# A change to a kernel

A Trainium2 kernel in Tile. Each change is traced through the code before it is run; then its result is given, and at the end why.

## The inputs

From the reference program:

~~~python
D_MODEL = 1024
BATCH = 1
SEQ = 256
DEPTH = 2
HEAD_DIM = 64
MIX_WIDTH = D_MODEL
N_MIXERS = 4
GROUP_WIDTH = MIX_WIDTH // N_MIXERS
DIL_HEADS = GROUP_WIDTH // HEAD_DIM
DIL_PATTERNS = ((128, 1), (512, 4), (2048, 16))
DIL_MAX_WIN = 2048
Q_BLOCK = 128
NSA_HEADS = GROUP_WIDTH // HEAD_DIM
NSA_CMP_LEN = 32
NSA_CMP_STRIDE = 16
NSA_CMP_HIDDEN = 256
NSA_SEL_LEN = 64
NSA_TOPN = 16
NSA_WIN = 512
NSA_BRANCHES = 3
FORCE_BONUS = 1.0e4
GLA_HEADS = 4
GLA_DV = GROUP_WIDTH // GLA_HEADS
GLA_DK = GLA_DV // 2
GLA_RANK = 16
GLA_TAU = 16.0
GLA_CHUNK = 16
S5_GROUP = 16
S5_GROUPS = GROUP_WIDTH // S5_GROUP
S5_STATE = 64
D_FF = 2752
N_EXPERTS = 8
TOP_K = 2
D_FF_EXPERT = 3584
N_SOFTMAX_HEADS = DIL_HEADS + NSA_HEADS
EPS = 1e-6
NEG_INF = -1e30
PROJ_WIDTH = sum(w for _, w in PROJ_LAYOUT)
kernel_name = "hybrid_parallel_mixer_block"
~~~

The reference program's inputs, by name, type and shape:

~~~text
x: float32 [1, 256, 1024]
norm1_g: float32 [2, 1024]
w_in: float32 [2, 1024, 2460]
dil_qk_g: float32 [2, 2, 64]
nsa_qk_g: float32 [2, 4, 64]
nsa_cmp_pos: float32 [2, 2, 32, 64]
nsa_cmp_w1: float32 [2, 2, 2048, 256]
nsa_cmp_w2: float32 [2, 2, 256, 64]
gla_wa2: float32 [2, 16, 128]
gla_ba: float32 [2, 128]
gla_norm_g: float32 [2, 64]
s5_a_re: float32 [2, 16, 64]
s5_a_im: float32 [2, 16, 64]
s5_b_re: float32 [2, 16, 64, 16]
s5_b_im: float32 [2, 16, 64, 16]
s5_c_re: float32 [2, 16, 16, 64]
s5_c_im: float32 [2, 16, 16, 64]
s5_d: float32 [2, 256]
s5_log_dt: float32 [2, 16]
s5_glu_w: float32 [2, 256, 256]
s5_glu_b: float32 [2, 256]
out_norm_g: float32 [2, 1024]
w_out: float32 [2, 1024, 1024]
norm2_g: float32 [2, 1024]
ffn_w_gate: float32 [1, 1024, 2752]
ffn_w_up: float32 [1, 1024, 2752]
ffn_w_down: float32 [1, 2752, 1024]
moe_router_w: float32 [1, 1024, 8]
moe_router_b: float32 [1, 8]
moe_w_gate: float32 [1, 8, 1024, 3584]
moe_w_up: float32 [1, 8, 1024, 3584]
moe_w_down: float32 [1, 8, 3584, 1024]
~~~

## The kernel

This version passes the check below. Parts that the changes do not touch are left out, as marked.

~~~python
import math
from contextlib import ExitStack
import numpy as np
import concourse.bass as bass
import concourse.tile as tile
from concourse import mybir
F32 = mybir.dt.float32
F32R = mybir.dt.float32r
I32 = mybir.dt.int32
AF = mybir.ActivationFunctionType
ALU = mybir.AluOpType
AX = mybir.AxisListType
E = mybir.EngineType
P = 128
# ... lines 15 to 20 left out
NE = 8
# ... lines 22 to 35 left out
TWO_PI = 2.0 * math.pi
PI_A = 6.28125
PI_B = 0.0019350051879882812
# ... lines 39 to 42 left out
PI_C = TWO_PI - PI_A - PI_B
# ... lines 44 to 57 left out
PARW = _o
CST = {}
_o = 0
for _n, _w in (("id", 128), ("o256", 128), ("b64", 128), ("sl", 32), ("hm", 4), ("h2", 2), ("du", 256)):
    CST[_n] = (_o, _w)
    _o += _w
CSTW = _o
# ... lines 65 to 70 stand in the diff
CA = {"bd": (0, 1024), "bn": (1024, 1024), "cb": (2048, 128), "cv": (2176, 128)}
CAW = 2304
def _constants():
    c = np.zeros((P, CSTW), np.float32)
    def put(n, v):
        o, w = CST[n]
        c[:, o:o + w] = np.asarray(v, np.float32).reshape(P, w)
# ... lines 78 to 82 left out
    put("sl", (p[:, None] % 32 == np.arange(32)[None, :] % 16) & (np.arange(32)[None, :] % 16 < 15)
# ... lines 84 to 113 left out
    mult = (d <= 128).astype(np.float64) + (d % 4 == 0) + (d % 16 == 0)
# ... lines 115 to 120 left out
    sl = (2.0 ** (-2.0 * np.arange(4) - 1))[None, None, :, None]
    dist = tt - (cc * 16 + 31)
    val = (dist >= 0) & (cc < 15) & (sl > 0)
    a[:, 0:1024] = bd.reshape(P, -1)
    a[:, 1024:2048] = bn.reshape(P, -1)
    a[:, 2048:2176] = np.where(val, -sl * dist, NEGB).reshape(P, -1)
    a[:, 2176:2304] = val.reshape(P, -1)
    return c, g, a, cm
def _layout(inp):
# ... lines 130 to 135 left out
    def put(n, l, v, rows=slice(None)):
# ... lines 137 to 140 left out
    for l in range(L):
# ... lines 142 to 157 left out
        put("wa2", l, f["gla_wa2"][l], slice(0, 16))
        put("wa2", l, f["gla_ba"][l][None], slice(64, 65))
# ... lines 160 to 181 left out
    def cols(l, *names):
        out = []
        for n in names:
            if isinstance(n, int):
                out.append(np.zeros((D, n), np.float32))
            else:
                o, w = OFF[n]
                out.append(f["w_in"][l][:, o:o + w])
# ... lines 190 to 213 left out
    for g in range(FFG):
        a, b = 256 * g, min(256 * g + 256, D_FF)
        for i, k in enumerate(("ffn_w_gate", "ffn_w_up")):
# ... lines 217 to 225 left out
    moe = np.empty((NE, 7, 6, P, 2048), np.float32)
    for i, k in enumerate(("moe_w_gate", "moe_w_up")):
        w = f[k][0].reshape(NE, 2, 4, P, 7, 512)
        moe[:, :, 2 * i:2 * i + 2] = w.transpose(0, 4, 1, 3, 2, 5).reshape(NE, 7, 2, P, 2048)
    w = f["moe_w_down"][0].reshape(NE, 7, 2, 2, P, D)
    moe[:, :, 4:6] = w.transpose(0, 1, 2, 4, 3, 5).reshape(NE, 7, 2, P, 2048)
# ... lines 232 to 235 left out
class Build:
# ... lines 237 to 244 left out
    def mm(self, out, lhsT, rhs, start, stop):
        self.nc.tensor.matmul(out, lhsT, rhs, start=start, stop=stop, skip_group_check=True)
    def weights(self, cx, name, ring, hl, keep=0):
        self.ring, self.nhl, self.iraw, self.ihl, self.keep = ring, hl, 0, 0, keep
        if ring.strip("w"):
            self.wx = cx.enter_context(self.tc.tile_pool(name=name, bufs=1, side="right", reuse_waits="tile"))
    def load(self, src, cuts=1, halves=2):
# ... lines 252 to 254 left out
        for c in range(cuts):
            s = slice(2048 // cuts * c, 2048 // cuts * (c + 1))
            s = slice(s.start, min(s.stop, 1024 * halves))
# ... lines 258 to 262 left out
    def split(self, raw, g=None, tail=None, start=1, key=None, place=None):
        out = []
        for j, r in enumerate(raw):
            eng = g[j] if type(g) is tuple else g
            if key is not None and LO[self.l][2 * key + j] == "g":
                eng = self.nc.gpsimd
            if place and j == 0:
                hi, lo = place
                r = r.rearrange("p (a b) -> p a b", a=8)
            else:
                i = self.ihl % (HL + self.nhl)
                self.ihl += 1
                pool, n = (self.wx, self.nhl) if i < self.nhl else (self.wp, HL)
                hi = pool.tile([P, 1024], F32R, name="whi", tag="whi", bufs=n)
                lo = pool.tile([P, 1024], F32R, name="wlo", tag="wlo", bufs=n)
            self.last_hi = self.nc.scalar.activation(hi, r, AF.Copy).ins
            def sub(lo=lo, r=r, hi=hi, eng=eng or self.nc.vector):
                self.last_lo = eng.tensor_sub(lo, r, hi.bitcast(F32)).ins
            if tail is not None and j >= start:
                tail.append(sub)
            else:
                sub()
            out.append((hi, lo))
        return out
# ... lines 287 to 294 left out
    def rsqrt(self, pool, out, in_, scale, tag):
        nc = self.nc
        nc.scalar.activation(out, in_, AF.Ln, bias=self.eps, scale=scale)
        nc.scalar.activation(out, out, AF.Exp, scale=-0.5)
    def run(self):
        tc, nc, a = self.tc, self.nc, self.a
        with ExitStack() as ctx:
# ... lines 302 to 304 left out
            self.id = cp.tile([P, P], F32, name="id")
# ... lines 306 to 309 left out
            with tc.tile_pool(name="tabp", bufs=1, reuse_waits="tile") as self.tabp:
                s5p = self.tabp.tile([P, 72], F32, name="s5p")
                nc.scalar.dma_start(s5p, a["s5p"])
                for T in range(2):
                    for h in range(2):
                        c = slice(512 * h, 512 * h + 512)
# ... lines 316 to 352 left out
    def reduce_(self, pool, x, n, inv, parts):
        g = self.nc.vector
        k, r, t = (pool.tile([P, n], F32, name=f"rd{i}", tag=f"rd{i}") for i in range(3))
        g.tensor_scalar(k, x, inv, MAGIC, op0=ALU.mult, op1=ALU.add)
        g.tensor_scalar(k, k, -MAGIC, None, op0=ALU.add)
# ... lines 358 to 362 left out
    def exp_acc(self, out, in_, pool, n, coef):
# ... lines 364 to 369 left out
        g.tensor_scalar(k, k, 127.0, 8388608.0, op0=ALU.add, op1=ALU.mult)
        g.tensor_copy(ti, k)
        g.tensor_mul(out, q[:, 0], ti.bitcast(F32))
    def s5_setup(self, s5p):
# ... lines 374 to 380 left out
        with tc.tile_pool(name="s5t", bufs=1, side="right") as sp:
# ... lines 382 to 392 left out
            _, r = self.reduce_(sp, th, n, 1.0 / TWO_PI, (PI_A, PI_B, PI_C))
# ... lines 394 to 398 left out
            g.tensor_scalar(c, c, 1.0, None, op0=ALU.add)
# ... lines 400 to 402 left out
            g.tensor_scalar(c, m1, -2.0, 1.0, op0=ALU.mult, op1=ALU.add)
# ... lines 404 to 406 left out
            g.tensor_scalar(m1, m1, -0.5, 1.5, op0=ALU.mult, op1=ALU.add)
# ... lines 408 to 411 left out
            g.tensor_scalar(k, k, -1.0, None, op0=ALU.add)
# ... lines 413 to 422 left out
    def s5_tables(self, l, pool):
# ... lines 424 to 443 left out
        for m in range(8):
            for i in range(6, 8):
# ... lines 446 to 448 left out
                nc.scalar.activation(t[:, :, :w], tab[:, :, m, 0:w], AF.Copy, scale=sn)
                v.scalar_tensor_tensor(tab[:, 0, m, w:2 * w], tab[:, 0, m, 0:w], cs, t[:, 1, :w],
                                       op0=ALU.mult, op1=ALU.subtract)
                v.scalar_tensor_tensor(tab[:, 1, m, w:2 * w], tab[:, 1, m, 0:w], cs, t[:, 0, :w],
                                       op0=ALU.mult, op1=ALU.add)
        return tab
    def norm_T(self, pool, gain, hi, lo, tags, first=None):
# ... lines 456 to 460 left out
        half = [slice(512 * h, 512 * h + 512) for h in range(2)]
        with self.tc.manual_schedule(engines={E.Activation, E.DVE}):
            self.norm_body(gain, hi, lo, tags, ss, eb, rs, xn, half, first)
    def norm_body(self, gain, hi, lo, tags, ss, eb, rs, xn, half, first):
        nc, v = self.nc, self.nc.vector
        if first:
            q = self.x[:, 1, half[0]]
            v.tensor_tensor_reduce(xn[:, 1, half[0]], q, q, 1.0, 0.0, op0=ALU.mult, op1=ALU.add, accum_out=ss[:, 1, 0:1])
        for T in range(2):
            c = slice(T, T + 1)
            for h in range(2):
                if not (first and T and h == 0):
                    nc.scalar.activation(xn[:, T, half[h]], self.x[:, T, half[h]], AF.Square,
                                         accum_out=ss[:, T, h:h + 1])
                if h == 0:
                    nc.scalar.activation(eb[:, c], ss[:, T, 0:1], AF.Identity, bias=self.eps, scale=1.0 / D)
            nc.scalar.activation(rs[:, c], ss[:, T, 1:2], AF.Ln, bias=eb[:, c], scale=1.0 / D)
            nc.scalar.activation(rs[:, c], rs[:, c], AF.Exp, scale=-0.5)
            for h in range(2):
                v.tensor_scalar(xn[:, T, half[h]], self.x[:, T, half[h]], rs[:, c], None, op0=ALU.mult)
        tail = []
        if first:
            self.pre = self.split(first, tail=tail, key=0)
        for kp in range(4):
# ... lines 485 to 488 left out
                    nc.tensor.transpose(ps[:, j, T, :], xn[:, T, k * P:(k + 1) * P], self.cst_("id"))
            blocks = [(2 * kp + j, ps[:, j].rearrange("p a b -> p (a b)")) for j in range(2)]
            for k, src in blocks:
                i1 = nc.scalar.activation(hi[:, k, :], src, AF.Copy, scale=gain[:, k:k + 1])
# ... lines 493 to 497 left out
        self.last = (i1.ins, self.last_lo if first else i2.ins)
    def after(self):
        cx = ExitStack()
# ... lines 501 to 505 left out
        for _ in range(n):
            self.mm(t, w, x, True, True)
    def layer(self, l):
        tc, nc, a = self.tc, self.nc, self.a
        with ExitStack() as lx:
            self.weights(lx, f"wl{l}", "w" * RAW, 0)
            hp = lx.enter_context(tc.tile_pool(name=f"hp{l}", bufs=2, reuse_waits="tile"))
# ... lines 513 to 519 left out
    def ps(self, tag, shape, name):
        return self.pp.tile(shape, F32, name=name, tag=tag, bufs=self.psb[tag])
    def groups_T(self, hT, groups, tail=False):
        hi, lo = hT
# ... lines 524 to 547 left out
    def mixers(self, l, hp, lp):
        tc, nc, a = self.tc, self.nc, self.a
        self.l = l
        hi = hp.tile([P, 8, S], F32R, name="hhi", tag="hT")
        lo = hp.tile([P, 8, S], F32R, name="hlo", tag="hT")
# ... lines 553 to 563 left out
        self.hT = (hi, lo)
        with ExitStack() as mx:
            ap, sp, gp = (mx.enter_context(tc.tile_pool(name=f"{n}{l}", bufs=1, reuse_waits="tile"))
# ... lines 567 to 587 left out
    def wout(self, l, m):
        ws = [c for c in ORDER[l] if c in "0123"]
        W = self.split(self.load(self.a["wout"][l, m]), key=10 + m)
        first, last = m == int(ws[0]), m == int(ws[-1])
        for T in range(2):
# ... lines 593 to 614 left out
    def p_kc(self):
# ... lines 616 to 624 left out
        pc = self.ps("a", [P, 2, S], "w_cmp")
# ... lines 626 to 668 left out
    def p_gv(self):
        nc, r, lp, win = self.nc, self.r, self.lp, self.a["win"][self.l]
        hi, lo = self.hT
# ... lines 672 to 685 left out
        for T in range(2):
            nc.scalar.activation(gv[:, T], pv[T], AF.Copy)
        yield
    def p_gr(self):
        nc, r, gp, win = self.nc, self.r, self.gp, self.a["win"][self.l]
        hi, lo = self.hT
# ... lines 692 to 709 left out
        for T in range(2):
            nc.scalar.activation(sq[:, T], y[:, T], AF.Square, accum_out=ss[:, T:T + 1])
        self.rsqrt(ap, rs, ss, 1.0 / S, "xr")
        for T in range(2):
# ... lines 714 to 717 left out
                nc.tensor.transpose(t[:, k, T], y[:, T, k * P:k * P + P], self.cst_("id"))
# ... lines 719 to 745 left out
        nc.scalar.activation(out, out, AF.Exp, scale=-1.0)
# ... lines 747 to 830 left out
    def m_gla(self):
# ... lines 832 to 844 left out
        for T in range(2):
# ... lines 846 to 857 left out
        for T in range(2):
# ... lines 859 to 862 left out
        for T in range(2):
            g.tensor_mul(ST[:, T], idb, ds[:, T, :, None].to_broadcast([P, 4, P]))
        yield
        for lp in range(4):
# ... lines 867 to 871 left out
            nc.scalar.activation(E, L.rearrange("p a b c -> p a (b c)"), AF.Exp, scale=1.0 / 16)
            K = gp.tile([P, 2, S], F32, name="gK")
            v.tensor_mul(K, E, gk[:, None, :].to_broadcast([P, 2, S]))
            for j in range(2):
# ... lines 876 to 894 left out
                else:
                    self.mm(sc.rearrange("p (h t) -> p h t", h=4), K[:, j, 0:P], Q, True, True)
                    nc.scalar.activation(SX, sc.rearrange("p (h t) -> p h t", h=4), AF.Copy)
# ... lines 898 to 905 left out
        for h in range(4):
            hh = slice(64 * h, 64 * h + 64)
            self.mm(op[:, h], ST[:, 0, h], gv[:, 0, hh], True, True)
            self.mm(op[:, 4 + h], ST[:, 1, h], gv[:, 1, hh], True, False)
            self.mm(op[:, 4 + h], SX[:, h], gv[:, 0, hh], False, True)
# ... lines 911 to 913 left out
        v.tensor_reduce(ss, sq, axis=AX.X, op=ALU.add)
# ... lines 915 to 934 left out
    def softmax_seg(self, out, ps, bias, nm, den):
        nc = self.nc
        nc.vector.tensor_tensor_reduce(out, ps, bias, -0.125, 3.0e38, op0=ALU.add, op1=ALU.min, accum_out=nm)
        nc.scalar.activation(out, out, AF.Exp, bias=nm, scale=-1.0, accum_out=den)
    def m_dil(self):
# ... lines 940 to 969 left out
        pt = ap.tile([P, 4, P], F32, name="pt", bufs=2)
        nc.scalar.activation(pt, t, AF.Copy)
        for h in range(4):
            c = slice(256 + 64 * h, 256 + 64 * h + 64)
            self.mm(op[:, h], pt[:, h], gv[:, 0, c], True, True)
        yield
        for tl in range(2):
# ... lines 977 to 985 left out
            pt = ap.tile([P, 2, 2, P], F32, name="pt", bufs=2)
            nc.scalar.activation(pt, t, AF.Copy)
            for pr in range(2):
                h = 2 * tl + pr
                c = slice(256 + 64 * h, 256 + 64 * h + 64)
                for k in range(2):
                    self.mm(op[:, 4 + h], pt[:, pr, k], gv[:, k, c], k == 0, k == 1)
# ... lines 993 to 1001 left out
    def m_nsa(self):
# ... lines 1003 to 1015 left out
        nc.scalar.activation(nvT, nk[:, 1], AF.Copy)
# ... lines 1017 to 1021 left out
        for T in range(2):
            nc.tensor.transpose(t[:, T], nvT[:, T * P:T * P + P], idn)
        nc.scalar.activation(nv, t, AF.Copy)
# ... lines 1025 to 1035 left out
        for tl in range(2):
# ... lines 1037 to 1045 left out
            pt = ap.tile([P, 2, 2, P], F32, name="pt", bufs=2)
            nc.scalar.activation(pt, t, AF.Copy)
            for pr in range(2):
                for br in range(2):
                    self.mm(op[:, 4 * tl + 2 * pr + br], pt[:, pr, br], nv[:, 0, 64 * br:64 * br + 64], True, True)
            yield
        nc.scalar.activation(osb[:, 0], op, AF.Copy)
        op = self.ps("o", [P, 8, 64], "no1")
        for h in range(4):
# ... lines 1055 to 1064 left out
            pt = ap.tile([P, 2, 2, P], F32, name="pt", bufs=2)
            nc.scalar.activation(pt, t, AF.Copy)
            for br in range(2):
                for k in range(2):
                    self.mm(op[:, 2 * h + br], pt[:, br, k], nv[:, k, 64 * br:64 * br + 64], k == 0, k == 1)
            if h < 3:
                yield
        nc.scalar.activation(osb[:, 1], op, AF.Copy)
        yield
    def m_cmp(self):
# ... lines 1075 to 1079 left out
        for j in range(2):
            raws = [self.load(self.a["cw1"][self.l, i, j]) for i in range(2)]
            for jj in range(4):
                for i in range(2):
                    for e in range(2):
                        q = 2 * i + e
                        J = 2 * jj + e
                        self.mm(hid[32 * q:32 * q + 32], blk[:, i, 8 * j + J, :],
                                raws[i][J // 4][:, 256 * (J % 4):256 * (J % 4) + 256], j == 0 and jj == 0, j == 1 and jj == 3)
        hr = ap.tile([P, S], F32, name="chr", tag="nkn")
        nc.scalar.activation(hr, hid, AF.Copy)
        hp = self.ps("t", [P, 2, 32], "chT")
        for k in range(2):
            self.mm(hp[:, k], hr[:, k * P:k * P + P], self.cst_("sl"), True, True)
        hT = ap.tile([P, 2, 32], F32, name="chT")
# ... lines 1095 to 1097 left out
        self.gelu(hT, hy, [P, 2, 32])
        hV = ap.tile([P, 2, 4, 32], F32, name="chV")
        g.memset(hV, 0.0)
        g.tensor_copy(hV[:, :, :, 0:16], hT[:, :, None, 16:32].to_broadcast([P, 2, 4, 16]))
# ... lines 1102 to 1104 left out
        for k in range(2):
            self.mm(kc, w2k[:, k], hT[:, k, 0:16], k == 0, k == 1)
# ... lines 1107 to 1130 left out
        for T in range(2):
            nc.tensor.transpose(gt[:, T, 0:12], ag[32:44, T * P:T * P + P], idn[32:44, 32:44])
        ga = ap.tile([P, 2, 12], F32, name="nga")
        nc.scalar.activation(ga, gt[:, :, 0:12], AF.Exp, scale=-1.0)
        v.tensor_scalar(ga, ga, 1.0, 1e37, op0=ALU.add, op1=ALU.min)
# ... lines 1136 to 1138 left out
        for T in range(2):
# ... lines 1140 to 1143 left out
        v.scalar_tensor_tensor(cp, csv, 0.125, cb, op0=ALU.mult, op1=ALU.add)
        cm = ap.tile([P, 8], F32, name="ncm")
        v.tensor_reduce(cm, cp, axis=AX.X, op=ALU.max)
        v.tensor_sub(cp, cp, cm[:, :, None].to_broadcast([P, 8, 16]))
        nc.scalar.activation(cp, cp, AF.Exp)
        v.tensor_reduce(cm, cp, axis=AX.X, op=ALU.add)
# ... lines 1150 to 1156 left out
        for T in range(2):
# ... lines 1158 to 1161 left out
        for T in range(2):
            self.mm(oc[:, T], cpt[:, T], vb.rearrange("p h d -> p (h d)"), True, True)
        y = self.sp.tile([P, 2, S], F32, name="ny", tag="s5cc")
        nc.scalar.activation(y, oc, AF.Copy)
# ... lines 1166 to 1182 left out
    def ffn(self, l):
        tc, nc, a = self.tc, self.nc, self.a
        v = nc.vector
        with ExitStack() as cx:
            fp = cx.enter_context(tc.tile_pool(name="fp", bufs=2, reuse_waits="tile"))
            self.weights(cx, "fw", "w" * RAW + "x" * 3, 2)
            self.ihl = 1
            self.psb = {"w": 4, "y": 4}
            self.pp = cx.enter_context(tc.tile_pool(name="fpp", bufs=1, space=bass.MemoryType.PSUM, reuse_waits="tile"))
            hi = fp.tile([P, 8, S], F32R, name="fhi", bufs=1)
            lo = fp.tile([P, 8, S], F32R, name="flo", bufs=1)
            pre = self.split(self.load(a["ffn"][0, 0]))
            with tc.tile_pool(name="fnp", bufs=1, reuse_waits="tile") as npool:
                self.norm_T(npool, self.gn[:, 2 * l + 1], hi, lo, "yyyy")
            hT = (hi, lo)
            y = [[self.ps("y", [P, 512], f"fy{T}{h}") for h in range(2)] for T in range(2)]
            def gateup(g):
                with self.after():
                    Wg = self.split(self.load(a["ffn"][g, 0])) if g else pre
                    Wu = self.split(self.load(a["ffn"][g, 1], 1, 2 if g < FFG - 1 else 1))
                hs = []
                ps = [self.ps("w", [P, 2, S], "fgu") for _ in range(2)]
                if g == 0:
                    for i, W in enumerate((Wg, Wu)):
                        self.groups_T(hT, [(W[j], ps[j][:, i], True) for j in range(2)])
                for j in range(2):
                    p = ps[j]
                    if g:
                        for i, W in enumerate((Wg, Wu)):
                            if j < len(W):
                                self.groups_T(hT, [(W[j], p[:, i], True)])
                    n = P if j < len(Wu) else P // 2
                    s = fp.tile([P, S], F32, name="fs")[:n]
                    self.silu = nc.scalar.activation(s, p[:n, 0], AF.Silu).ins
                    v.tensor_mul(s, s, p[:, 1] if n == P else p[n:, 0])
                    hh = fp.tile([P, S], F32R, name="fhh", bufs=4)[:n]
                    hl = fp.tile([P, S], F32R, name="fhl", bufs=4)[:n]
                    nc.scalar.activation(hh, s, AF.Copy)
                    v.tensor_sub(hl, s, hh.bitcast(F32))
                    hs.append((hh, hl))
                return hs
            def down(g, hs):
                W = self.split(self.load(a["ffn"][g, 2]))
                tiles = [(j, T) for j in range(2) for T in range(2)]
                if g == FFG - 1:
                    tiles.sort(key=lambda q: q[1])
                for j, T in tiles:
                    hh, hl = hs[j]
                    wh, wl = (w[:hh.shape[0]] for w in W[j])
                    s = slice(T * P, T * P + P)
                    for h in range(2):
                        c = slice(512 * h, 512 * h + 512)
                        f, e = g == 0 and j == 0, g == FFG - 1 and j == 1
                        self.mm(y[T][h], hh[:, s], wh[:, c], f, False)
                        self.mm(y[T][h], hh[:, s], wl[:, c], False, False)
                        self.mm(y[T][h], hl[:, s], wh[:, c], False, e)
            pend = None
            for g in range(FFG):
                cur = gateup(g)
                if pend:
                    down(g - 1, pend)
# ... lines 1244 to 1247 left out
            down(FFG - 1, pend)
            for T in range(2):
                for h in range(2):
                    c = slice(512 * h, 512 * h + 512)
                    v.tensor_add(self.x[:, T, c], self.x[:, T, c], y[T][h])
            self.dump(f"xf{l}", self.x)
    def route(self, mo, then):
# ... lines 1255 to 1259 left out
        self.g2 = g2 = self.gn[:, 3]
# ... lines 1261 to 1268 left out
        self.order = mo.tile([P, 8], I32, name="rorder")
        self.cw2 = self.kp.tile([P, 2, 8], F32, name="cw2")
        self.ovf = self.kp.tile([P, 1], I32, name="ovf")
        lg, rank, sel = (M([2, 8], n) for n in ("rlgs", "rrank", "rsel"))
        ii, tm = (M([2, 2, 8], n) for n in ("ri", "rtm"))
        ss, rs = M([2], "rss"), M([2], "rrs")
        with tc.tile_pool(name="rt", bufs=1, reuse_waits="tile") as rp:
            rwg = rp.tile([P, 8, 8], F32, name="rwg")
# ... lines 1277 to 1283 stand in the diff
            def turned(T):
                for k in range(8):
                    nc.tensor.transpose(ps[T][k // 4][:, k % 4], self.x[:, T, k * P:k * P + P], idn)
                nc.scalar.activation(xT[:, 0:4, T], ps[T][0], AF.Copy)
                v.tensor_copy(xT[:, 4:8, T], ps[T][1])
            then(0, (g, v), None)
            square(0)
# ... lines 1291 to 1299 left out
            for T in range(2):
                v.tensor_scalar(xn[:, T], self.x[:, T], rs[:, T:T + 1], None, op0=ALU.mult)
                nc.scalar.activation(xh[:, T], xn[:, T], AF.Copy)
                g.tensor_sub(xl[:, T], xn[:, T], xh[:, T].bitcast(F32))
            for T in range(2):
                v.scalar_tensor_tensor(lg[:, T], t[:, T, 0], rs[:, T:T + 1], rb, op0=ALU.mult, op1=ALU.add)
# ... lines 1306 to 1315 left out
            v.tensor_reduce(rank, G, axis=AX.X, op=ALU.add)
        v.tensor_scalar(sel, rank, 1.5, None, op0=ALU.is_lt)
        m, w = M([2, 2], "rm"), M([2, 2], "rwt")
        pp_ = self.ps("t", [P, 2, 8], "rpos")
        tri = cm[:, 192:320]
        self.mm(pp_, tri, sel, True, False)
        self.mm(pp_[:, 1], ones, sel[:, 0], False, True)
        v.tensor_scalar(ii[:, 0], rank, 0.5, None, op0=ALU.is_lt)
        v.tensor_sub(ii[:, 1], sel, ii[:, 0])
        v.tensor_mul(tm, ii, lg[:, None].to_broadcast([P, 2, 2, 8]))
# ... lines 1326 to 1334 stand in the diff
        pm = M([8, 8], "rpm")
        no = cm[:, 456:464]
        mx = M([1], "rmx")
        def count():
            q = self.ps("t", [P, 8], "rcn")
            for T in range(2):
# ... lines 1341 to 1347 stand in the diff
            count,
            lambda: v.scalar_tensor_tensor(key, cn, 8.0, cm[:, 448:456], op0=ALU.mult, op1=ALU.add),
            lambda: v.tensor_tensor(pm, key[:, None, :].to_broadcast([P, 8, 8]),
                                    key[:, :, None].to_broadcast([P, 8, 8]), op=ALU.is_gt),
            lambda: v.tensor_reduce(erank, pm, axis=AX.X, op=ALU.add),
            lambda: v.tensor_tensor(pm, erank[:, None, :].to_broadcast([P, 8, 8]),
                                    no[:, :, None].to_broadcast([P, 8, 8]), op=ALU.is_equal),
            lambda: v.tensor_scalar(w[:, 0], w[:, 1], 1.0, None, op0=ALU.add),
# ... lines 1356 to 1361 left out
            lambda: v.tensor_reduce(key, pm, axis=AX.X, op=ALU.add),
            lambda: v.tensor_copy(self.order, key),
            lambda: v.tensor_scalar(cap, erank, NHEAVY - 0.5, 64.0, op0=ALU.is_lt, op1=ALU.mult),
            lambda: v.tensor_scalar(cap, cap, 64.0, None, op0=ALU.add),
# ... lines 1366 to 1368 left out
            lambda: v.tensor_reduce(mx, cap, axis=AX.X, op=ALU.max),
# ... lines 1370 to 1372 left out
        onehot((0,))
# ... lines 1374 to 1377 left out
        return xh, xl, Dm, slot[:, 2:4], onehot, rest
    def moe(self):
        with self.tc.tile_pool(name="kp", bufs=1, reuse_waits="tile") as self.kp:
            self.overflow(*self.experts())
    def experts(self):
        tc, nc, a = self.tc, self.nc, self.a
        v, g = nc.vector, nc.gpsimd
# ... lines 1385 to 1391 stand in the diff
            self.rw = ip.tile([P, 8, 8], F32, name="rw")
# ... lines 1393 to 1399 stand in the diff
            def then(i, eng, tail):
                pre.insert(0, self.split(raws[i], eng, tail, 0))
                if i == 0:
# ... lines 1403 to 1411 stand in the diff
                late.append((self.block + d, f))
            def source(e, c, i):
                if e == 0:
                    return a["moe"][0, c, i]
                if e not in reg:
                    reg[e] = nc.values_load(self.order[0:1, e:e + 1], engines=(E.SP,), min_val=0, max_val=NE - 1,
                                            skip_runtime_bounds_check_because="it is a rank of eight")
                return a["moe"][bass.ds(reg[e], 1), c, i].rearrange("o p f -> p (o f)")
            self.block = 0
            def get(*i):
                self.block += 1
                if pre:
                    return pre.pop()
                if i == (0, 0, 2):
                    W = third + self.split(raws[2][1:])
                else:
                    raw = self.load(source(*i), 2 if i == (NE - 1, 6, 5) else 1)
                    if i[0] >= NHEAVY and i[2] in WHOLE:
                        W = self.split(raw[:1]) + [(raw[1],)]
# ... lines 1431 to 1443 stand in the diff
                    for T in range(2):
# ... lines 1445 to 1468 stand in the diff
                    return
                wh, wl = w
                self.mm(out, x[0], wh, first, False)
                self.mm(out, x[0], wl, False, last and len(x) == 1)
                if len(x) > 1:
                    self.mm(out, x[1], wh, False, last)
            hooks = {}
            def at(i):
                for f in hooks.pop(i, ()):
# ... lines 1478 to 1485 stand in the diff
                        W = get(e, c, 2 * w + hf)
                        for kk in range(4):
                            k = 4 * hf + kk
# ... lines 1489 to 1504 stand in the diff
                    at(2 * w + 1)
                return [h, u] if few else [h]
            def turned(h):
                t = self.ps("t", [P, 4, P], "mht")
# ... lines 1509 to 1520 stand in the diff
            def turn_gate(hs, hT):
                t = turned(hs[0])
                s = mp.tile([P, 4, 64], F32, name="mfs", bufs=1)
                hT.append(s)
                later(lambda: nc.scalar.activation(s, t[:, :, 64:P], AF.Copy))
                later(lambda: v.tensor_add(s, t[:, :, 0:64], s))
                later(lambda: nc.scalar.activation(s, s, AF.Silu), 3)
# ... lines 1528 to 1535 stand in the diff
                later(lambda: v.tensor_mul(s, s, u))
                later(lambda: nc.scalar.activation(hx[:, :, 0:64], s, AF.Copy), 3)
                later(lambda: v.tensor_sub(hx[:, :, 64:P], s, hx[:, :, 0:64].bitcast(F32)), 3)
            def down(e, c, y, hT):
                for i in range(2):
                    W = get(e, c, 4 + i)
                    for jj in range(2):
                        j = 2 * i + jj
                        for hf in range(2):
                            s = slice(512 * hf, 512 * hf + 512)
                            products(y[hf], [q[:, j] for q in hT], [q[:, s] for q in W[jj]],
# ... lines 1547 to 1565 stand in the diff
                return c
            def flush(all=False):
                for due, f in late[:]:
# ... lines 1569 to 1630 stand in the diff
    def overflow(self, xh, xl):
        tc, nc, a = self.tc, self.nc, self.a
        v = nc.vector
        idn = self.cst_("id")
        n = nc.values_load(self.ovf[0:1, 0:1], min_val=0, max_val=P)
        with tc.If(n > 0), ExitStack() as cx:
            op = cx.enter_context(tc.tile_pool(name="ovp", bufs=1))
            dp = cx.enter_context(tc.tile_pool(name="ovd", bufs=1, space=bass.MemoryType.DRAM))
            self.psb = {"w": 2, "t": 1, "y": 4}
            self.pp = cx.enter_context(tc.tile_pool(name="ovps", bufs=1, space=bass.MemoryType.PSUM))
            cd = dp.tile([NE, P, 2], F32, name="ocd")
# ... lines 1642 to 1646 left out
            hT = op.tile([P, 8, S], F32, name="ohT")
            for k in range(8):
# ... lines 1649 to 1651 left out
                v.tensor_scalar(hT[:, k], t.rearrange("p a b -> p (a b)"), self.g2[:, k:k + 1], None, op0=ALU.mult)
            with tc.For_i(0, NE, 1) as e:
                cw = op.tile([P, 2], F32, name="ocw")
                nc.sync.dma_start(cw, cd[bass.ds(e, 1)].rearrange("o p t -> p (o t)"))
                y = [[self.ps("y", [P, 512], f"oy{T}{h}") for h in range(2)] for T in range(2)]
                for c in range(7):
                    ws = []
                    for i in range(6):
                        w = op.tile([P, 2048], F32, name=f"ow{i}")
                        nc.sync.dma_start(w, a["moe"][bass.ds(e, 1), c, i].rearrange("o p f -> p (o f)"))
                        ws.append(w)
                    for j in range(4):
                        p = self.ps("w", [P, 2, S], "ogu")
                        for i in range(2):
                            for k in range(8):
                                o = 512 * (k % 4) + P * j
                                self.mm(p[:, i], ws[2 * i + k // 4][:, o:o + P], hT[:, k], k == 0, k == 7)
# ... lines 1669 to 1671 left out
                        for T in range(2):
                            for hf in range(2):
                                o = 1024 * (j % 2) + 512 * hf
                                self.mm(y[T][hf], h[:, T * P:T * P + P], ws[4 + j // 2][:, o:o + 512],
                                        c == 0 and j == 0, c == 6 and j == 3)
                for T in range(2):
                    for hf in range(2):
                        c = slice(512 * hf, 512 * hf + 512)
                        v.scalar_tensor_tensor(self.x[:, T, c], y[T][hf], cw[:, T:T + 1], self.x[:, T, c],
                                               op0=ALU.mult, op1=ALU.add)
            nc.sync.dma_start(self.out, self.x)
_INS = ["x", "gn", "cst", "cg", "ca", "cm", "par", "s5p", "win", "wout", "cw1", "ffn", "moe", "rw", "rb"]
def kernel(**inputs):
# ... lines 1685 to 1696 left out
    return r.results[0]["out_0"].reshape(1, S, D)
~~~

## The check

Each version is built for the chip and then run in the instruction-level simulator with its race detector on. The run must end, and the outputs must be finite and agree with the reference within bounds. A version can fail by a data race, a semaphore race, a deadlock, NaN or inf, wrong values, a read of memory that it has not written, or a refusal by the build. The simulator fills memory that was never written with NaN and refuses most reads of bytes that still belong to an earlier tile. Tile gives a tile its slot at its first write; tiles of one tag take their slots in the order in which the code first writes them, while other ready work may be reordered; a deadlock over slots is found when the kernel is built.

## Change 1, to the kernel above

~~~diff
--- before.py
+++ after.py
@@ -65,6 +65,7 @@
 CM = {"lt": (0, 64), "iota": (64, 128), "tri": (192, 128), "half": (320, 128), "key": (448, 8), "no": (456, 8)}
 CMW = 464
 NHEAVY = 4
+LAG = 3
 WHOLE = (1, 4)
 CG = {"M": (0, 1280), "mk": (1280, 448)}
 CGW = 1728
@@ -1277,7 +1278,7 @@
             g.tensor_mul(rwg, rw, g2[:, :, None].to_broadcast([P, 8, 8]))
             xT = rp.tile([P, 8, 2, P], F32, name="rxT")
             xn = rp.tile([P, 2, D], F32, name="rxn")
-            ps = [[self.ps(n, [P, 4, P], "rtr") for _ in range(2)] for n in "wc"]
+            ps = [[self.ps(n, [P, 4, P], "rtr") for _ in range(2)] for n in "wy"]
             t = self.ps("t", [P, 2, 8, 8], "rlg")
             square = lambda T: nc.scalar.activation(xn[:, T], self.x[:, T], AF.Square, accum_out=ss[:, T:T + 1])
             root = lambda T: self.rsqrt(mo, rs[:, T:T + 1], ss[:, T:T + 1], 1.0 / D, "nr")
@@ -1326,9 +1327,9 @@
         v.tensor_reduce(m, tm, axis=AX.X, op=ALU.add)
         v.tensor_mul(pos, pp_, sel)
         def onehot(group):
-            c = CM["half" if group[0] >= NHEAVY else "iota"][0]
             for T in range(2):
                 for i, n in enumerate(group):
+                    c = CM["half" if n >= NHEAVY else "iota"][0]
                     q = slot[:, T, n:n + 1] if n else pos[:, T, 0:1]
                     v.tensor_scalar(Dm[:, T, i], cm[:, c:c + P], q, None, op0=ALU.is_equal)
         cn, key, erank, cap = (M([8], n) for n in ("rcn", "rkey", "rer", "rcap"))
@@ -1341,7 +1342,7 @@
                 self.mm(q, ones, sel[:, T], T == 0, T == 1)
             v.tensor_copy(cn, q)
         def arrange():
-            pt = self.mp.tile([P, 4, 8, 8], F32, name="rpt", tag="DT")
+            pt = self.mp.tile([P, 4, 8, 8], F32, name="rpt", tag="DTf", bufs=1)
             v.tensor_mul(pt, table[:, :, None, :].to_broadcast([P, 4, 8, 8]), pm[:, None].to_broadcast([P, 4, 8, 8]))
             v.tensor_reduce(slot, pt, axis=AX.X, op=ALU.add)
         rest = [
@@ -1385,7 +1386,7 @@
         idn = self.cst_("id")
         with ExitStack() as cx:
             ip = cx.enter_context(tc.tile_pool(name="ip", bufs=1, side="right", reuse_waits="tile"))
-            self.weights(cx, "mw", "wwabcdefghiwww", 1, 14)
+            self.weights(cx, "mw", "wwabcdefghwww", 1, 13)
             raws = [self.load(a["moe"][0, 0, i]) for i in range(2)]
             self.rb = ip.tile([P, 8], F32, name="rb")
             self.cm = ip.tile([P, CMW], F32, name="cm")
@@ -1393,7 +1394,7 @@
             for t, src in ((self.rw, a["rw"].rearrange("p (k e) -> p k e", k=8)), (self.rb, a["rb"]), (self.cm, a["cm"])):
                 tc.keep_in_program_order(nc.sync.dma_start(t, src))
             mo = cx.enter_context(tc.tile_pool(name="mo", bufs=1, reuse_waits="tile"))
-            self.psb = {"w": 3, "y": 2, "t": 1, "c": 2}
+            self.psb = {"w": 2, "y": 2, "z": 2, "t": 1, "c": 1}
             self.pp = cx.enter_context(tc.tile_pool(name="mpp", bufs=1, space=bass.MemoryType.PSUM, reuse_waits="tile"))
             pre = []
             cx.enter_context(tc.manual_schedule(engines={E.Activation, E.DVE, E.Pool}))
@@ -1403,9 +1404,12 @@
                     raws.append(self.load(a["moe"][0, 0, 2]))
             xh, xl, Dm, comb, onehot, rest = self.route(mo, then)
             mp = self.mp = cx.enter_context(tc.tile_pool(name="mp", bufs=2, reuse_waits="tile"))
-            Xh, Xl = (mp.tile([P, 8, 3, P], F32R, name=n, bufs=1) for n in ("Xh", "Xl"))
+            X = mp.tile([P, 8, 7, P], F32R, name="X", bufs=1)
             def place(e):
-                return (1 + e // 2 % 2) if e % 2 else 0
+                return e % 2 if e < NHEAVY else 2 + (e - NHEAVY) % 2
+            def stationary(e, k):
+                u = place(e)
+                return [X[:, k, i] for i in ((u, u + 4) if e < NHEAVY else (u,))]
             late = []
             reg = {0: 0}
             def later(f, d=2):
@@ -1431,13 +1435,15 @@
                     else:
                         W = self.split(raw)
                 flush()
-                if rest and i > (0, 1):
-                    rest.pop(0)()
+                for _ in range(2):
+                    if rest and self.block > 3:
+                        rest.pop(0)()
                 return W
             def gather(group, part, tag):
                 n = len(group)
                 m = 4 // n
-                sl = slice(0, place(group[1]) + 1, place(group[1])) if n > 1 else slice(place(group[0]), place(group[0]) + 1)
+                a_, b_ = place(group[0]), place(group[-1])
+                sl = slice(a_, b_ + 1, max(b_ - a_, 1))
                 p = self.ps(tag, [P, m, n, P], "mgat")
                 for j in range(m):
                     c = slice((m * part + j) * P, (m * part + j) * P + P)
@@ -1445,24 +1451,24 @@
                         r = Dm[:, T, 0:n]
                         self.mm(p[:, j], xh[:, T, c], r, T == 0, False)
                         self.mm(p[:, j], xl[:, T, c], r, False, T == 1)
-                few = group[0] >= NHEAVY
-                hi, lo = (slice(0, 64), slice(64, P)) if few else (slice(0, P),) * 2
                 def out():
                     for j in range(m):
                         k = m * part + j
-                        nc.scalar.activation(Xh[:, k, sl, hi], p[:, j, :, hi], AF.Copy, scale=self.g2[:, k:k + 1])
+                        nc.scalar.activation(X[:, k, sl], p[:, j], AF.Copy, scale=self.g2[:, k:k + 1])
                     for j in range(m):
                         k = m * part + j
-                        v.scalar_tensor_tensor((Xh if few else Xl)[:, k, sl, lo], p[:, j, :, lo], self.g2[:, k:k + 1],
-                                               Xh[:, k, sl, hi].bitcast(F32), op0=ALU.mult, op1=ALU.subtract)
+                        for i, e in enumerate(group):
+                            o = X[:, k, place(e) + 4] if e < NHEAVY else X[:, k, place(e), 64:P]
+                            q = slice(0 if e < NHEAVY else 64, P)
+                            v.scalar_tensor_tensor(o, p[:, j, i, q], self.g2[:, k:k + 1], X[:, k, place(e), q].bitcast(F32),
+                                                   op0=ALU.mult, op1=ALU.subtract)
                 return out
-            def slots(i):
-                t = self.ps("t", [P, 2, P], "mdt")
+            def slots(e, i):
+                t = self.ps("c", [P, 2, P], "mdt")
                 for T in range(2):
                     nc.tensor.transpose(t[:, T], Dm[:, T, i].bitcast(F32), idn)
-                DT = mp.tile([P, 2, P], F32R, name="DT")
-                later(lambda: nc.scalar.activation(DT, t, AF.Copy))
-                return DT
+                DT[e] = mp.tile([P, 2, P], F32R, name="DT", tag="DT" if e < NHEAVY else "DTf", bufs=1)
+                later(lambda: nc.scalar.activation(DT[e], t, AF.Copy))
             def products(out, x, w, first, last):
                 if len(w) == 1:
                     self.mm(out, x[0].bitcast(F32), w[0], first, last)
@@ -1478,8 +1484,6 @@
                     f()
             def gateup(e, c):
                 few = e >= NHEAVY
-                j = place(e)
-                ps = []
                 for w in range(2):
                     p = self.ps("w", [P, 512], f"mgu{w}")
                     for hf in range(2):
@@ -1489,16 +1493,14 @@
                             w_ = W[kk // 2]
                             n, o = (4, p.rearrange("p (a b) -> p a b", a=4)) if len(w_[0].shape) == 3 else (512, p)
                             s = slice(n * (kk % 2), n * (kk % 2) + n)
-                            x = [q[:, k, j] for q in ((Xh,) if few else (Xh, Xl))]
-                            products(o, x, [q[:, s] for q in w_], k == 0, k == 7)
+                            products(o, stationary(e, k), [q[:, s] for q in w_], k == 0, k == 7)
                         if hf == 0:
                             at(2 * w)
-                    ps.append(p)
                     if w == 0:
                         h = mp.tile([P, 512], F32, name="mgs" if few else "mh", tag="mh", bufs=1)
                         later(lambda p=p: nc.scalar.activation(h, p, AF.Copy if few else AF.Silu))
                     elif few:
-                        u = mp.tile([P, 512], F32, name="mus", tag="mhl", bufs=1)
+                        u = mp.tile([P, 512], F32, name="mus", bufs=1)
                         later(lambda p=p: nc.scalar.activation(u, p, AF.Copy))
                     else:
                         later(lambda p=p: v.tensor_mul(h, h, p))
@@ -1509,12 +1511,9 @@
                 for j in range(4):
                     nc.tensor.transpose(t[:, j], h[:, j * P:j * P + P], idn)
                 return t
-            def turn(hs, hT, last=False):
+            def turn(hs, hT):
                 t = turned(hs[0])
-                if last:
-                    hh, hl = (q[:, 0:4, 0] for q in (Xh, Xl))
-                else:
-                    hh, hl = (mp.tile([P, 4, P], F32R, name=n, tag=n, bufs=1) for n in ("mhh", "mhl"))
+                hh, hl = (mp.tile([P, 4, P], F32R, name=n, tag=n, bufs=1) for n in ("mhh", "mhl"))
                 hT += [hh, hl]
                 later(lambda: nc.scalar.activation(hh, t, AF.Copy))
                 later(lambda: v.tensor_sub(hl, t, hh.bitcast(F32)))
@@ -1528,8 +1527,8 @@
             def turn_up(hs, hT, last=False):
                 t = turned(hs[1])
                 s = hT.pop()
-                u = mp.tile([P, 4, 64], F32, name="mfu", tag="mhl", bufs=1)
-                hx = Xh[:, 0:4, 0] if last else mp.tile([P, 4, P], F32R, name="mhx", tag="mhh", bufs=1)
+                u = mp.tile([P, 4, 64], F32, name="mfu", bufs=1)
+                hx = X[:, 0:4, 0] if last else mp.tile([P, 4, P], F32R, name="mhx", tag="mhh", bufs=1)
                 hT.append(hx)
                 later(lambda: nc.scalar.activation(u, t[:, :, 64:P], AF.Copy))
                 later(lambda: v.tensor_add(u, t[:, :, 0:64], u))
@@ -1547,19 +1546,20 @@
                                      c == 0 and j == 0, c == 6 and j == 3)
                     at(4 + i)
             def rows(e, hf):
-                return [t[:, 4 * hf:4 * hf + 4, place(e)] for t in (Xh, Xl)]
+                return [X[:, 4 * hf:4 * hf + 4, i] for i in (place(e), place(e) + 4 if e < NHEAVY else 6)]
             def collect(e, y):
                 for hf in range(2):
                     yh, yl = rows(e, hf)
                     q = y[hf].rearrange("p (a b) -> p a b", a=4)
                     later(lambda yh=yh, q=q: nc.scalar.activation(yh, q, AF.Copy), 1 + hf)
                     later(lambda yl=yl, yh=yh, q=q: v.tensor_sub(yl, q, yh.bitcast(F32)), 1 + hf)
-            def combine(e, DT, T, hf):
+                later(lambda: done.add(e), 2)
+            def combine(e, T, hf, tag="c"):
                 yh, yl = rows(e, hf)
-                p = self.ps("c", [P, 512], "mco")
+                p = self.ps(tag, [P, 512], "mco")
                 q = p.rearrange("p (a b) -> p a b", a=4)
-                self.mm(q, DT[:, T], yh, True, False)
-                self.mm(q, DT[:, T], yl, False, True)
+                self.mm(q, DT[e][:, T], yh, True, False)
+                self.mm(q, DT[e][:, T], yl, False, True)
                 c = slice(512 * hf, 512 * hf + 512)
                 later(lambda: v.scalar_tensor_tensor(
                     self.x[:, T, c], p, comb[:, T, e:e + 1], self.x[:, T, c], op0=ALU.mult, op1=ALU.add))
@@ -1569,62 +1569,89 @@
                     if all or due <= self.block:
                         late.remove((due, f))
                         f()
-            third = self.split(raws[2][:1], g, place=[t[:, :, 2] for t in (Xh, Xl)])
+            third = self.split(raws[2][:1], g, place=[X[:, :, i] for i in (3, 6)])
             for part in range(2):
-                gather((0,), part, "c")()
-            prev = None
-            DT = [None] * NE
-            groups = {0: ((1,), 4, 5, 2), 1: ((2, 3), 1, 2, 4), 3: ((4, 5), 1, 2, 4), 5: ((6, 7), 1, 2, 4)}
+                gather((0,), part, "cz"[part])()
+            done, DT = set(), [None] * NE
+            rest.append(lambda: done.add("order"))
+            jobs = []
+            def job(f, *a, after=None):
+                jobs.append((after, lambda: f(*a)))
+            def hot(group):
+                def f():
+                    onehot(group)
+                    done.add(group)
+                later(f, 1)
+            def fetch(group, part):
+                later(gather(group, part, "c"))
+            def prepare(group):
+                job(hot, group, after="order")
+                for part in range(2 * len(group)):
+                    job(fetch, group, part, after=group)
+            def results(e):
+                for hf in range(2):
+                    for T in range(2):
+                        job(combine, e, T, hf, after=e)
+            job(slots, 0, 0)
+            prepare((1, NHEAVY))
+            job(slots, NHEAVY, 1)
+            for e in range(NHEAVY - 1):
+                group = tuple(i for i in (e + 2, NHEAVY + 1 + e) if NHEAVY > i or i > NHEAVY)
+                results(e)
+                job(slots, e + 1, 0)
+                prepare(group)
+                results(NHEAVY + e)
+                job(slots, group[-1], len(group) - 1)
+            results(NHEAVY - 1)
+            def work():
+                if jobs and (jobs[0][0] is None or jobs[0][0] in done):
+                    jobs.pop(0)[1]()
             def hook(i, f):
                 hooks.setdefault(i, []).append(f)
-            for e in range(NE):
-                y = [self.ps("y", [P, 512], f"my{i}") for i in range(2)]
-                for c in range(7):
-                    hT = []
-                    if prev:
-                        pe, pc, py, ph = prev
-                        if len(ph) == 1:
-                            hook(1, lambda: turn(ph, hT))
-                        else:
-                            hT.append(half)
-                            hook(0, lambda: turn_up(ph, hT))
-                    if e and c == 1:
-                        for hf in range(2):
-                            for T in range(2):
-                                hook(1 + 2 * hf, lambda T=T, hf=hf: combine(e - 1, DT[e - 1], T, hf))
-                    if e in groups:
-                        group, hot, first, n = groups[e]
-                        if first <= c < first + n:
-                            hook(1, lambda: later(gather(group, c - first, "c")))
-                    h = gateup(e, c)
-                    if len(h) > 1:
-                        box = []
-                        hook(4, lambda: turn_gate(h, box))
-                    if prev:
-                        down(pe, pc, py, hT)
-                        if pc == 6:
-                            collect(pe, py)
-                    for i in sorted(hooks):
-                        at(i)
-                    half = box[0] if len(h) > 1 else None
-                    prev = (e, c, y, h)
-                    if e < 2 and c == 0:
-                        DT[e] = slots(0)
-                    if e and e % 2 == 0 and c in (2, 4):
-                        DT[e + c // 4] = slots(c // 4)
-                    if e in groups and c == hot:
-                        later(lambda group=group: onehot(group), 1)
-            pe, pc, py, ph = prev
+            prev, half, ys = None, None, {}
+            many, few = ([(e, c) for e in r for c in range(7)] for r in (range(NHEAVY), range(NHEAVY, NE)))
+            order = many[:LAG]
+            for i, q in enumerate(few):
+                order += [q] + many[LAG + i:LAG + i + 1]
+            for e, c in order:
+                if c == 0:
+                    ys[e] = [self.ps("y" if e < NHEAVY else "z", [P, 512], f"my{i}") for i in range(2)]
+                hT = []
+                if prev:
+                    pe, pc, ph = prev
+                    if len(ph) == 1:
+                        hook(1, lambda: turn(ph, hT))
+                    else:
+                        hT.append(half)
+                        hook(0, lambda: turn_up(ph, hT))
+                for i in (1, 3, 5):
+                    hook(i, work)
+                h = gateup(e, c)
+                box = []
+                if len(h) > 1:
+                    hook(4, lambda: turn_gate(h, box))
+                if prev:
+                    down(pe, pc, ys[pe], hT)
+                    if pc == 6:
+                        collect(pe, ys[pe])
+                for i in sorted(hooks):
+                    at(i)
+                half = box[0] if box else None
+                prev = (e, c, h)
+            pe, pc, ph = prev
             flush(True)
+            while jobs:
+                jobs.pop(0)[1]()
+                flush(True)
             hT = [half]
             turn_up(ph, hT, True)
             flush(True)
-            down(pe, pc, py, hT)
-            collect(pe, py)
+            down(pe, pc, ys[pe], hT)
+            collect(pe, ys[pe])
             flush(True)
             for hf in range(2):
                 for T in range(2):
-                    c = combine(pe, DT[pe], T, hf)
+                    c = combine(pe, T, hf, "cw"[T])
                     flush(True)
                     (nc.scalar if T else nc.sync).dma_start(self.out[:, T, c], self.x[:, T, c])
         return xh, xl
~~~

### Trace

**Step 1. Hunks in order.**
- `LAG = 3` is new and is read when `order` is built.
- Route's transposes use PSUM tags `w` and `y` instead of `w` and `c`.
- `onehot` picks the `iota` or `half` column per expert.
- `rpt` moves to tag `DTf`, one buffer.
- The raw ring loses one letter, and `keep` goes from 14 to 13.
- `psb` becomes w2, y2, z2, t1, c1.
- `X` [P,8,7,P] replaces `Xh`/`Xl`; `place` and `stationary` give its indices.
- `get` pops two `rest` items per call once `self.block > 3`.
- `gather` writes `X`; `slots` moves to tag `c` and fills `DT[e]`.
- `mus` and `mfu` get tags of their own; `turn` loses `last`.
- `rows`, `collect` and `combine` use `X`, `DT[e]` and `done`.
- The main loop interleaves heavy experts 0..3 with light experts 4..7. The fixed `groups` schedule becomes a `jobs` queue drained by `work`.

**Step 2. PSUM and SBUF.** Banks: 2+2+2+1+1 = 8 of 8, each tile at most 2 KiB. Route's `wy` takes two of each tag, which exist. `X` is 8·7·128·4 = 28672 bytes against 24576 before (+4096). `mus` adds 2048 and `mfu` 1024. `DT` and `DTf` together equal the two old `DT` buffers. One raw tile fewer should return 8 KiB if it is a [P,2048] fp32 tile; the ring code is left out. No overflow shows.

**Step 3. Indices of `X`.** Is any clash visible? Heavy experts use 0/4 or 1/5. Light experts use 2 or 3, with hi and lo in column halves. Index 6 holds light low rows. `third` sits in 3 and 6 during block 3, before expert 5 or any light `collect`. Group slices: (1,4) gives 1:3:1, (2,5) gives 0:4:3, (3,6) gives 1:3:1, (7,) gives 3:4:1. Each selects the right places. `gather` writes hi over all 128 columns, then, for a light expert, lo in place over 64:128; both ACT and DVE may read the PSUM operand. No clash on paper.

**Step 4. Tag `c` with one buffer.** Its users among the jobs are `slots`, `fetch` and `combine`, each with readers delayed by two blocks. `work` runs at hooks 1, 3, 5, normally two blocks apart, so each reader is emitted before the next `c` tile. In the first trip hooks 3 and 5 both run at block 4, but the queue head is then `hot`, which waits on `"order"`. No cycle found here.

**Step 5. `Dm` and `DT` order.** Jobs run: slots(0,0); hot(1,4); four fetches; slots(4,1); results(0); slots(1,0); hot(2,5); and so on. Each `slots` reads `Dm` before the next `hot` rewrites it. `DT[1]` is written only after the combines of expert 0 are emitted. This holds.

**Step 6. Block numbers.** `get` adds one to `self.block`. Trip 0 has no `prev`, so it makes four calls: blocks 1 to 4. Later trips make four in `gateup` and two in `down`: trip 1 is 5–10, trip 2 is 11–16, trip 3 is 17–22.

The order starts `many[:LAG]` = (0,0), (0,1), (0,2), and then `order += [q] + ...` puts (4,0) next. So expert 4 is trip 3, and its first matmuls follow `get` number 17. These read `stationary(4, k)` = `X[:, k, 2]`, with k 0..3 at block 17 and k 4..7 at block 18.

**Step 7. Does the `order` read come after its write?** `source` for e = 4 calls `values_load(self.order...)` at block 17. The copy `v.tensor_copy(self.order, key)` follows count, key, pm, erank, pm, w and at most six left-out lines, so it is at most the 14th item. Two pops per block from block 4 reach it by block 10. That read is safe.

**Step 8. Who writes `X[:, k, 2]` before block 17?** Only the fetches of group (1,4): part r covers k = 2r and 2r+1. `third` fills places 3 and 6, and the initial gather fills 0 and 4. Place 2 has no earlier writer in the printed lines.

The chain is: `hot` needs `"order"`, which is appended as the last item of `rest`. The printed items alone are count, key, pm, erank, pm, w, key, order, cap, cap and mx, which is 11. With the marker that makes at least 12, and `arrange` must run somewhere as well. Pops through block b number 2(b−3), so 12 items end no earlier than block 9.

Trip 1 runs `work` after blocks 6, 8 and 10. The best case is therefore `hot` at block 10, with `later(f, 1)` due at block 11.

**Step 9. Best case for the fetches.** One `work` runs one job. Part 0 goes at block 12, part 1 at 14, part 2 at 16, and part 3 at hook 1 of trip 3, after block 18. Each result is written by `later(gather(...))` with d = 2: blocks 14, 16, 18, 20.

At block 18 `gateup(4, 0)` emits matmuls over k = 4..7. The writes for k = 6 and 7 are emitted only at block 20, two blocks too late. Even the most favourable count misses.

**Step 10. A likelier count.** The left-out ranges allow about 22 items plus the marker. With 20 in all, `rest` ends at block 13. `hot` then goes at block 14 and is due at 15. Part 0 goes at block 16 with its write due at 18, and parts 1 to 3 go after blocks 18, 20 and 22. At block 17 the first matmul already reads `X[:, 0, 2]` unwritten. More items only delay it further.

**Step 11. Could something hold the matmul back?** `work` merely checks `jobs[0][0] in done`; `gateup` checks nothing and does not drain `jobs`. Tile derives dependencies from accesses already traced, so a write traced after a read becomes a write-after-read and cannot feed it. `X` already has its slot, through `third`, so the read is of bytes in a live tile that no instruction has written. Those bytes are NaN fill or an earlier tile's contents. Since `self.mp` opens after the `rt` pool closed, either is possible.

**Step 12. Remaining places.** For later light experts, head-of-line waiting in `jobs` may also be tight, but their places (index 3 by `third`, index 2 by expert 4) would hold other values, and these reads come after trip 3. The tail drains `jobs`, ends on (7,6), and calls `turn_up` with `X[:, 0:4, 0]`, by then free of expert 2. `mh`, `mus` and `mfs` are read before their next writes.

**Step 13. Weighing.** The fault of steps 8 to 11 is fixed by emission order, so it holds on every schedule: with `LAG = 3`, expert 4's gate projection is issued before all of its gathered rows are written. It comes in the fourth trip, ahead of any other suspicion. The forecast is a refused read of unwritten or foreign bytes. NaN in the output is the alternative appearance of the same fault.

Verdict before the run: it reads memory that it has not written, or goes out of bounds (chance of passing: 5 in 100).

### Result

The version read memory that it had not written, or went out of bounds.

~~~text
RuntimeError: Attempt to read data for sbuf tensor X_5607 (id: 817) accessed memory that's potentially conflicting with
  - rxT_5490 (line 1279, 
~~~

## Trying a fix

Steps 8 to 11 found it: `X_5607` is read at place 2 by expert 4 in trip 3, before the group (1, 4) fetches write it. The bytes still belong to `rxT_5490`, line 1279. Expert 4 must start after block 26, so `LAG = 5`.

~~~diff
--- before.py
+++ after.py
@@ -66,5 +66,5 @@
 CMW = 464
 NHEAVY = 4
-LAG = 3
+LAG = 5
 WHOLE = (1, 4)
 CG = {"M": (0, 1280), "mk": (1280, 448)}
~~~

With 22 items plus the marker, `rest` ends by block 15, `hot` runs at 16, and the last gathered write comes by block 26. Trip 5 starts at block 29. Later fetches also precede their deadlines: group (2, 5) ends in trip 13 against 19, (3, 6) in 27 against 33, (7,) in 40 against 47. The main risk is a second fault hidden so far, in the ring or the tail. Chance of passing: 85 in 100.

The patched version passed the check.

The run confirms that starting expert 4 two trips later closes the fault; it does not prove each hunk, nor was the patched version run on a chip. "22 items plus the marker" guesses at left-out lines, so "must start after block 26" is too strict: twelve items would end the writes at block 20. Five light trips, not three, now run without heavy ones between them. `gateup` still checks nothing; popping `rest` faster is another place to mend it.

## Why change 1 failed

The rule is the check's: it refuses most reads of bytes that are still an earlier tile's, this one among them. Before the change, the fixed `groups` table kept it: entry `3: ((4, 5), 1, 2, 4)` gathered expert 4's rows in trips 2 to 5 of expert 3, and expert 4 came after them. A chip is harmed too by the code, since nothing holds the matmuls and expert 4 multiplies leftover bytes.

The trace in hindsight. The verdict was right. Steps 8 and 9 decided it and hold: the best-case count already misses, so the verdict did not need the left-out items. Step 10's twenty items, and its "about 22", were guesses at left-out lines. Step 11 left open NaN fill or an earlier tile's contents; the message settles it as an earlier tile's. Step 12's "may also be tight" for later light experts was left open; the patched version keeps the job order and passed the check, but it gives those experts' fetches more trips before their reads, so its run does not settle the question for `LAG = 3`.

To carry over. When a fixed schedule becomes a job queue polled at hooks, count in emission blocks the last write of each operand against the first matmul that reads it, including every gate such as the `"order"` marker; nothing in this queue makes the consumer wait.
